# A change to a kernel

A Trainium2 kernel in Tile. Each change is traced through the code before it is run; then its result is given, and at the end why.

## The inputs

From the reference program:

~~~python
D_MODEL = 1024
BATCH = 1
SEQ = 1024
DEPTH = 1
CHUNK = 64
D_SSM = D_MODEL // 2
SSM_GROUP = 16
N_GROUPS = D_SSM // SSM_GROUP
STATE = 64
N_HEADS = 8
HEAD_DIM = 64
D_ATTN = N_HEADS * HEAD_DIM
D_IN = D_SSM + 3 * D_ATTN
D_FF = 4 * D_MODEL
Q_BLOCK = 128
EPS = 1e-6
DT_MIN = 1e-3
DT_MAX = 1e-1
kernel_name = "hybrid_s5_stickbreaking_gated_block"
_drawn_inputs = setup_inputs
def setup_inputs(seed: int = 0) -> dict:
    key = jax.random.key(seed)
    ks = jax.random.split(key, 22)
    f32 = jnp.float32
    def nrm(k, shape, scale):
        return jax.random.normal(k, shape, f32) * scale
    x = nrm(ks[0], (BATCH, SEQ, D_MODEL), 1.0)
    norm_mix = 1.0 + nrm(ks[1], (DEPTH, D_MODEL), 0.02)
    w_in = nrm(ks[2], (DEPTH, D_MODEL, D_IN), D_MODEL ** -0.5)
    A_re = -0.5 + nrm(ks[3], (DEPTH, N_GROUPS, STATE), 0.01)
    A_im = jnp.pi * jnp.arange(STATE, dtype=f32) + nrm(ks[4], (DEPTH, N_GROUPS, STATE), 0.01)
    log_dt = jax.random.uniform(ks[5], (DEPTH, N_GROUPS), f32, math.log(DT_MIN), math.log(DT_MAX))
    B_re = nrm(ks[6], (DEPTH, N_GROUPS, STATE, SSM_GROUP), (2 * SSM_GROUP) ** -0.5)
    B_im = nrm(ks[7], (DEPTH, N_GROUPS, STATE, SSM_GROUP), (2 * SSM_GROUP) ** -0.5)
    C_re = nrm(ks[8], (DEPTH, N_GROUPS, SSM_GROUP, STATE), STATE ** -0.5)
    C_im = nrm(ks[9], (DEPTH, N_GROUPS, SSM_GROUP, STATE), STATE ** -0.5)
    D_skip = nrm(ks[10], (DEPTH, D_SSM), 1.0)
    w_glu = nrm(ks[11], (DEPTH, D_SSM, D_SSM), D_SSM ** -0.5)
    b_glu = nrm(ks[12], (DEPTH, D_SSM), 0.02)
    w_up_ssm = nrm(ks[13], (DEPTH, D_SSM, D_MODEL), D_SSM ** -0.5)
    w_up_attn = nrm(ks[14], (DEPTH, D_ATTN, D_MODEL), D_ATTN ** -0.5)
    w_gate = nrm(ks[15], (DEPTH, D_MODEL, 2 * D_MODEL), D_MODEL ** -0.5)
    b_gate = nrm(ks[16], (DEPTH, 2 * D_MODEL), 0.02)
    w_out = nrm(ks[17], (DEPTH, D_MODEL, D_MODEL), D_MODEL ** -0.5)
    norm_mlp = 1.0 + nrm(ks[18], (DEPTH, D_MODEL), 0.02)
    w_ff1 = nrm(ks[19], (DEPTH, D_MODEL, D_FF), D_MODEL ** -0.5)
    w_ff2 = nrm(ks[20], (DEPTH, D_FF, D_MODEL), D_FF ** -0.5)
    norm_final = 1.0 + nrm(ks[21], (D_MODEL,), 0.02)
    return {"x": x, "norm_mix": norm_mix, "w_in": w_in, "A_re": A_re, "A_im": A_im,
            "log_dt": log_dt, "B_re": B_re, "B_im": B_im, "C_re": C_re, "C_im": C_im,
            "D_skip": D_skip, "w_glu": w_glu, "b_glu": b_glu, "w_up_ssm": w_up_ssm,
            "w_up_attn": w_up_attn, "w_gate": w_gate, "b_gate": b_gate, "w_out": w_out,
            "norm_mlp": norm_mlp, "w_ff1": w_ff1, "w_ff2": w_ff2, "norm_final": norm_final}
def setup_inputs(seed=0):
    import zlib
    import numpy as np
    out = dict(_drawn_inputs(seed))
    spreads = {}
    factors = {'norm_mix': 5.266,
     'A_re': 200.0,
     'A_im': 79.128,
     'log_dt': 81.368,
     'B_re': 157.36,
     'B_im': 155.744,
     'C_re': 155.568,
     'C_im': 160.472,
     'b_glu': 29.336,
     'b_gate': 8.0,
     'norm_mlp': 3.335,
     'norm_final': 21.186}
    for name, (base, spread) in spreads.items():
        noise = np.random.default_rng([zlib.crc32(name.encode()), seed]).standard_normal(out[name].shape)
        drawn = base * np.exp(spread * noise) if base else spread * noise
        out[name] = __import__('jax').numpy.asarray(drawn.astype(out[name].dtype))
    for name, factor in factors.items():
        out[name] = (out[name] * factor).astype(out[name].dtype)
    return out
~~~

## The kernel

This version passes the check below. Parts that the changes do not touch are left out, as marked.

~~~python
import math
from contextlib import ExitStack
import concourse.bass as bass
import concourse.tile as tile
from concourse import mybir
from concourse._compat import with_exitstack
F32 = mybir.dt.float32
F32R = mybir.dt.float32r
BF16 = mybir.dt.bfloat16
I32 = mybir.dt.int32
AF = mybir.ActivationFunctionType
ALU = mybir.AluOpType
PSUM = bass.MemoryType.PSUM
P = 128
T = 1024
D = 1024
KB = D // P
TB = T // P
NH = 8
GP = 16
L = 8
EPS = 1e-6
MASKED = -1.0e30
MAGIC = 12582912.0
PREPARED = (0, 4, 5, 6)
GATES = list(range(16))
PLAIN = 1
BEFORE_Y = 18
SUMS_EACH = 1
BESIDE_Y = 4
LOADS = [(2, 3), (6, 0)]
ONACT = ()
TLO = (0, 1, 2, 3)
TTAG = ("a", "q", "a", "q")
ADDG = (1,)
SUMG = (3, 5, 6, 7)
SQA = (0, 2, 3, 4, 6)
LOV = (3,)
BETWEEN = ["", "", "", "", "", "0", "1", ""]
WOV = ()
WOR = ["raw", "raw", "raw", "q", "raw", "q", "raw", "q"]
WOA = (0, 1)
WOAT = (5, 6)
MGG = ()
LAGS = (6, 7)
SLOTS = {"raw": 2, "w": 6, "q": 3, "h": 8, "a": 24, "t": 2}
BANKS = {"mm": 2, "z": 3, "tr": 2, "av": 1}
@with_exitstack
def layer_kernel(ctx: ExitStack, tc: tile.TileContext, a, out):
    nc = tc.nc
    V, G, S, PE = nc.vector, nc.gpsimd, nc.scalar, nc.tensor
    cp = ctx.enter_context(tc.tile_pool(name="const", bufs=1))
    sb = ctx.enter_context(tc.tile_pool(name="slots", bufs=1))
    pp = ctx.enter_context(tc.tile_pool(name="psum", bufs=1, space=PSUM))
    dp = ctx.enter_context(tc.tile_pool(name="dram", bufs=1, space=bass.MemoryType.DRAM))
    count = [0]
    early = ExitStack()
    beside = dict.fromkeys(("e", "four"), early.enter_context(tc.tile_pool(name="early", bufs=1)))
    beside = {"e": (beside["e"], 2), "four": (beside["four"], 1)}
    def stored(x, queue):
        count[0] += 1
        d = dp.tile([P, 1024], F32, tag=f"dram{count[0]}", name=f"dram{count[0]}")
        queue.dma_start(d, x)
        return d
    def load(src, tag):
        x = slot(tag)
        nc.sync.dma_start(x, src)
        return x
    def slot(tag, dtype=F32, cols=1024):
        count[0] += 1
        pool, bufs = beside.get(tag) or (sb, SLOTS[tag])
        return pool.tile([P, cols], dtype, tag=tag, bufs=bufs, name=f"{tag}{count[0]}")
    places = [0, None]
    def place():
        if places[1] is None:
            places[1] = slot("four", cols=4096)
        places[0] += 1
        o = (places[0] - 1) % 4 * 1024
        return places[1][:, o:o + 1024]
    def bank(tag, dtype=F32):
        count[0] += 1
        return pp.tile([P, 512], dtype, tag=tag, bufs=BANKS[tag], name=f"{tag}{count[0]}")
    def f32(x):
        return x.bitcast(F32)
    iext = cp.tile([P, 15, 16], F32, name="iext")
    G.memset(iext, 0.0)
    G.affine_select(out=iext[:, 0:8, :].rearrange("p a b -> p (a b)"),
                    in_=iext[:, 0:8, :].rearrange("p a b -> p (a b)"),
                    compare_op=ALU.not_equal, fill=1.0, base=0, pattern=[[-1, P]], channel_multiplier=1)
    iflat = iext.rearrange("p a b -> p (a b)")
    ident = iflat[:, 0:P]
    identb = cp.tile([P, P], BF16, name="identb")
    V.tensor_copy(identb, ident)
    maskb = cp.tile([P, P], BF16, name="maskb")
    G.memset(maskb, 0.0)
    G.affine_select(out=maskb, in_=maskb, compare_op=ALU.is_gt, fill=MASKED, base=0, pattern=[[-1, P]],
                    channel_multiplier=1)
    vec = cp.tile([P, 36], F32, name="vec")
    ones = cp.tile([P, 1], F32, name="ones")
    V.memset(ones, 1.0)
    S.activation(ones, ones, AF.Sqrt)
    def load_w(src, tag="w"):
        return split_w(load(src, "raw"), tag)
    def split_w(raw, tag="w"):
        hi, lo = slot(tag, F32R), slot(tag, F32R)
        S.activation(hi, raw, AF.Copy)
        G.tensor_tensor(lo, raw, f32(hi), op=ALU.subtract)
        return hi, lo
    def ts(o, x, s1, op0, s2=None, op1=None, eng=None):
        if op1 is None:
            (eng or V).tensor_scalar(o, x, s1, None, op0=op0)
        else:
            (eng or V).tensor_scalar(o, x, s1, s2, op0=op0, op1=op1)
    def tt(o, x, y, op, eng=None):
        (eng or V).tensor_tensor(o, x, y, op=op)
    def stt(o, x, s, y, op0, op1):
        V.scalar_tensor_tensor(o, x, s, y, op0=op0, op1=op1)
    def mm3(ps, lh, rh, first, last, step=None):
        PE.matmul(ps, lhsT=lh[0], rhs=rh[0], start=first, stop=False)
        if step:
            step()
        PE.matmul(ps, lhsT=lh[0], rhs=rh[1], start=False, stop=False)
        if step:
            step()
        PE.matmul(ps, lhsT=lh[1], rhs=rh[0], start=False, stop=last)
    def at(x, *idx):
        return tuple(y[idx] for y in x)
    def project_T(wt, act, nkb, half, tag, off=0):
        ps = bank(tag)
        ht = slice(half * 512, half * 512 + 512)
        for kb in range(nkb):
            ws = slice(off + kb * P, off + kb * P + P)
            mm3(ps, at(wt, slice(None), ws), at(act[kb], slice(None), ht), kb == 0, kb == nkb - 1)
        return ps
    stat = cp.tile([P, 8, 8], F32, name="stat")
    def rstd_of(tb, n):
        ss, m, s, y, t = (stat[:, i, tb:tb + n] for i in range(5))
        V.tensor_scalar(m, ss, 1.0 / D, EPS, op0=ALU.mult, op1=ALU.add)
        S.activation(s, m, AF.Sqrt)
        V.reciprocal(y, s)
        V.tensor_tensor(t, y, y, op=ALU.mult)
        V.tensor_tensor(t, t, m, op=ALU.mult)
        V.tensor_scalar(t, t, -0.5, 1.5, op0=ALU.mult, op1=ALU.add)
        V.tensor_tensor(y, y, t, op=ALU.mult)
        return y
    def square_sum(nat, tb, junk, on_act):
        ss = stat[:, 0, tb:tb + 1]
        if on_act:
            S.activation(junk, nat, AF.Square, accum_out=ss)
        else:
            V.scalar_tensor_tensor(junk, nat, 1.0, nat, op0=ALU.mult, op1=ALU.mult, accum_out=ss)
    def normed(nat, tb, tag):
        ys = [slot(tag) for _ in nat]
        for i, (x, y) in enumerate(zip(nat, ys)):
            square_sum(x, tb + i, y, i == 0 or tb % 4 == 0)
        r = rstd_of(tb, len(nat))
        for i, (x, y) in enumerate(zip(nat, ys)):
            V.tensor_scalar(y, x, r[:, i:i + 1], None, op0=ALU.mult)
        return ys
    def transposed(ys, tb, write, pairs=((0, 1), (2, 3), (4, 5), (6, 7))):
        n = len(ys)
        for kbs in pairs:
            ps = bank("tr")
            for j in range(2):
                for i in range(n):
                    PE.transpose(ps[:, (n * j + i) * P:(n * j + i + 1) * P], ys[i][:, kbs[j] * P:(kbs[j] + 1) * P],
                                 ident)
            write(kbs, tb, [ps[:, j * n * P:(j + 1) * n * P] for j in range(2)])
    def gain(gcol, kb):
        return vec[:, gcol + kb:gcol + kb + 1]
    def split_into(dst, gcol):
        def write(kbs, tb, parts):
            for kb, pj in zip(kbs, parts):
                hi, lo = dst(kb, tb)
                S.activation(hi, pj, AF.Copy, scale=gain(gcol, kb))
                V.scalar_tensor_tensor(lo, pj, gain(gcol, kb), f32(hi), op0=ALU.mult, op1=ALU.subtract)
        return write
    uT = [(slot("a", F32R), slot("a", F32R)) for _ in range(KB)]
    nc.scalar.dma_start(vec, a["vec"])
    pk, sm = slot("h"), slot("h")
    xs, raw_w = [], []
    def load_in(n):
        for tb in range(len(xs), len(xs) + n):
            x = place() if tb < 4 else slot("e" if tb < 6 else "t")
            nc.sync.dma_start(x, a["x"][tb * P:(tb + 1) * P, :])
            xs.append(x)
    for n, m in LOADS:
        load_in(n)
        for j in range(len(raw_w), len(raw_w) + m):
            raw_w.append(load(a["wqkv"][4 * j], "raw" if j < 2 else "q"))
    nc.sync.dma_start(sm[:, 0:48], a["ssm_v"])
    last_norm = [None]
    def norm_in(tb):
        for i in range(2):
            square_sum(xs[tb + i], tb + i, slot("w"), tb + i in SQA)
        r = rstd_of(tb, 2)
        for i in range(2):
            last_norm[0] = V.tensor_scalar(xs[tb + i], xs[tb + i], r[:, i:i + 1], None, op0=ALU.mult)
    def turn_in(kb, tb, n):
        ps = bank(("tr", "tr", "z", "z", "av")[kb % 5])[:, 0:n * P]
        for i in range(n):
            PE.transpose(ps[:, i * P:(i + 1) * P], xs[tb + i][:, kb * P:(kb + 1) * P], ident)
        hi, lo = at(uT[kb], slice(None), slice(tb * P, (tb + n) * P))
        S.activation(hi, ps, AF.Copy, scale=gain(0, kb))
        V.scalar_tensor_tensor(lo, ps, gain(0, kb), f32(hi), op0=ALU.mult, op1=ALU.subtract)
# ... lines 206 to 214 left out
    def raw_out(r, ps, half):
        S.activation(r[:, half * 512:half * 512 + 512], ps, AF.Copy)
# ... lines 217 to 235 left out
    for j, (r, wt) in enumerate(zip(raws, raw_w)):
        raw_out(r, project_T(wt, uT, KB, 1, "mm"), 1)
        raw_of[j, 0] = stored(r, nc.sync)
    nc.sync.dma_start(pk, a["ssm_bc"])
    gates = {}
    for m in GATES[0:PLAIN]:
        wt, g = load_w(a["wgate"][m], "a"), slot("raw")
        for half in range(2):
            ps = project_T(wt, uT, KB, half, "mm")
            S.activation(g[:, half * 512:half * 512 + 512], ps, AF.Sigmoid, bias=vec[:, 16 + m:17 + m])
        gates[m] = stored(g, nc.sync)
    pkv = pk.rearrange("p (f g c) -> p f g c", f=4, g=GP)
    b_re, b_im, c_re, c_im = (pkv[:, i] for i in range(4))
    nsm = [0]
    def small(n=1):
        i = nsm[0]
        nsm[0] += n
        x = sm[:, i * 16:(i + n) * 16]
        return x if n == 1 else x.rearrange("p (n c) -> p n c", n=n)
    with tc.issue_after(last_norm[0].ins):
        pv = small(3)
        lre, lim, ldt = pv[:, 0], pv[:, 1], pv[:, 2]
        def rounded(x, scale):
            n = small()
            ts(n, x, scale, ALU.mult)
            ts(n, n, MAGIC, ALU.add)
            ts(n, n, MAGIC, ALU.subtract)
            return n
        def horner(z, coef):
            q = small()
            ts(q, z, coef[-1], ALU.mult)
            for c in coef[-2::-1]:
                stt(q, q, c, z, ALU.add, ALU.mult)
            return q
# ... lines 270 to 309 left out
        stt(st, sh, 2.0, ch, ALU.mult, ALU.mult)
        wr, t1, t2 = small(), small(), small()
        pr = small(10)
        pr = [pr[:, i] for i in range(10)]
        apm = small(20).rearrange("p (l r) g -> p l r g", r=2)
        tt(t1, er, cm1, ALU.mult)
        tt(wr, em1, t1, ALU.add)
        tt(pr[0], er, t1, ALU.add)
        def set_im(l, writer):
            writer(apm[:, l, 1])
            ts(apm[:, l, 0], apm[:, l, 1], -1.0, ALU.mult)
        set_im(0, lambda o: tt(o, er, st, ALU.mult))
        wi = apm[:, 0, 1]
        for l in range(1, 10):
            ar, ai = pr[l - 1], apm[:, l - 1, 1]
            tt(t1, ar, ar, ALU.mult)
            tt(t2, ai, ai, ALU.mult)
            tt(pr[l], t1, t2, ALU.subtract)
            set_im(l, lambda o: stt(o, ar, 2.0, ai, ALU.mult, ALU.mult))
        den, cfr, cfi = small(), small(), small()
        tt(t1, lre, lre, ALU.mult)
        tt(t2, lim, lim, ALU.mult)
        tt(den, t1, t2, ALU.add)
        V.reciprocal(den, den)
        tt(t1, wr, lre, ALU.mult)
        tt(t2, wi, lim, ALU.mult)
        tt(cfr, t1, t2, ALU.add)
        tt(cfr, cfr, den, ALU.mult)
        tt(t1, wi, lre, ALU.mult)
        tt(t2, wr, lim, ALU.mult)
        tt(cfi, t1, t2, ALU.subtract)
        tt(cfi, cfi, den, ALU.mult)
    cbd = slot("h")
# ... lines 343 to 354 left out
    def bc(x, gs, n):
        return x[:, gs].unsqueeze(2).unsqueeze(3).to_broadcast([P, gs.stop - gs.start, n, 16])
    def tmps(m, n, second):
        w = m * n * 16
        o = 512 if second else 0
        o2 = 512 if w > 256 else o + w
        return [tmp[:, i:i + w].rearrange("p (g n c) -> p g n c", g=m, n=n) for i in (o, o2)]
    def cmul(dr, di, sr, si, ar, ai, m, n, conj):
        ta, tb = tmps(m, n, conj)
        tt(ta, sr, ar, ALU.mult)
        tt(tb, si, ai, ALU.mult)
        tt(dr, ta, tb, ALU.add if conj else ALU.subtract)
        tt(ta, si, ar, ALU.mult)
        tt(tb, sr, ai, ALU.mult)
        tt(di, ta, tb, ALU.subtract if conj else ALU.add)
# ... lines 370 to 373 left out
    for l in range(3):
        n = 1 << l
        src, dst = slice(8 - n, 8), slice(8 - 2 * n, 8 - n)
        m = min(GP, 32 // n)
        for g in range(0, GP, m):
            gs = slice(g, g + m)
            cmul(av[:, 0, gs, dst], av[:, 1, gs, dst], av[:, 0, gs, src], av[:, 1, gs, src],
                 bc(pr[l], gs, n), bc(apm[:, l, 1], gs, n), m, n, False)
    aqv = four.rearrange("p (r g x) -> p r g x", r=2, g=GP)
    aqs = [aqv[:, :, q * 4:q * 4 + 4] for q in range(4)]
    lh, rh = slice(0, 512), slice(512, 1024)
    u_of = {n: [at(uT[k + 4 * (n > 1)], slice(None), rh if n == 3 else lh) for k in range(4)] for n in (1, 2, 3)}
    u_of.update({n: [None] * 4 for n in (4, 5, 6, 7)})
    def differences(k):
# ... lines 388 to 393 left out
        tt(g[:, lh], g[:, lh], g[:, rh], ALU.subtract)
        yield
        for n, x, tag in ((6, g[:, rh], "hwwa"), (7, f[:, rh], "hwwa"), (4, g[:, lh], "hwwq"), (5, f[:, lh], "")):
            if n == 5:
                yield
            if n == 5:
                hi, lo = at(uT[k], slice(None), rh)
# ... lines 401 to 406 left out
    def advance(x, n):
        for _ in range(n):
            next(x, None)
    apart = [differences(k) for k in range(4)]
    advance(apart[3], 2)
    advance(apart[0], 2)
    for q in range(4):
# ... lines 414 to 419 left out
        for l in range(3):
            n = 1 << l
            src, dst = slice(0, n), slice(n, 2 * n)
            cmul(cv[:, :, 0, dst], cv[:, :, 1, dst], cv[:, :, 0, src], cv[:, :, 1, src],
                 bc(pr[l], gq, n), bc(apm[:, l, 1], gq, n), 4, n, True)
        cst.append(stored(cq, nc.sync))
    def state_weights(q):
        bq = slot("e")
        for gh in range(2):
            ps = bank("z")
            for i in range(2):
                for r in range(2):
                    j = i * 2 + r
                    PE.transpose(ps[:, j * P:(j + 1) * P], aqs[q][:, r, gh * 2 + i], ident)
            S.activation(bq[:, gh * 512:(gh + 1) * 512], ps, AF.Copy)
        bst.append(bq.rearrange("p (g r x) -> p g r x", g=4, r=2))
    cb2 = cbd.rearrange("p (g r x) -> p g r x", g=GP, r=2)
    kc = dsk
    def lag(i):
        g, r = i // 2, i % 2
        PE.matmul(lag_ps[:, g * 32:g * 32 + 32], lhsT=aqs[g // 4][:, r, g % 4], rhs=cb2[:, g, r],
                  start=r == 0, stop=r == 1)
# ... lines 442 to 444 left out
    for s in range(L):
        ps = bank("mm")
        for kb in range(KB):
            step = (lambda: lag(next(lags))) if s in LAGS else None
            mm3(ps, at(uT[kb], slice(None), slice(s, T, L)),
                at(wss[kb // 2], slice(None), slice((kb % 2) * 512, (kb % 2) * 512 + 512)), kb == 0, kb == KB - 1, step)
# ... lines 451 to 459 left out
    for q in range(4):
        x = slot("a")
        for gh in range(2):
# ... lines 463 to 465 left out
            S.activation(x[:, gh * 512:(gh + 1) * 512], ps, AF.Copy)
        xq.append(stored(x, nc.sync))
        sv = states[:, :, q * 4:q * 4 + 4]
        V.memset(sv[:, :, :, 0:1], 0.0)
# ... lines 470 to 479 left out
    def pipelined(items, ahead):
        for i in range(len(items) + ahead):
            if i < len(items):
                items[i][0]()
            if i >= ahead:
                items[i - ahead][1]()
                yield
    def projected(blocks):
        st = {}
        src = [a["wgate"][p] if j == "g" else a["wqkv"][4 * j + p] for j, p in blocks]
        def keep(i):
            (j, p), r = blocks[i], st["r"][i]
            if j == "g":
                S.activation(r, r, AF.Sigmoid, bias=vec[:, 16 + p:17 + p])
                gates[p] = stored(r, nc.sync)
            else:
                raw_of[j, p] = stored(r, nc.sync)
        def operands(n):
            if n == 1:
                st["a"] = [load(x, "raw") for x in src]
            a11, a12, a21, a22 = (x[:, o] for x in st["a"] for o in (lh, rh))
            if n == 5:
# ... lines 502 to 544 left out
    def prefix_sums():
        for l, first in [(l, (2 << l) - 1) for l in range(7)] + [(l, (3 << l) - 1) for l in range(5, -1, -1)]:
# ... lines 547 to 550 left out
            for g in range(0, GP, m):
                gs = slice(g, g + m)
                dst = states[:, :, gs, first:first + (n - 1) * gap + 1:gap]
                src = states[:, :, gs, src0:src0 + (n - 1) * gap + 1:gap]
                ta, tb = (x[:, 0:2 * m * n].rearrange("p (r g k) -> p r g k", r=2, g=m) for x in tree)
                tt(ta, src, pr[l + 3][:, gs].unsqueeze(1).unsqueeze(3).to_broadcast([P, 2, m, n]), ALU.mult)
                tt(tb, src[:, ::-1], apm[:, l + 3, :, gs].unsqueeze(3).to_broadcast([P, 2, m, n]), ALU.mult)
                tt(dst, dst, ta, ALU.add)
                tt(dst, dst, tb, ALU.add)
                yield
    yT = []
    def ssm_y(q):
        c, x, tq = load(cst[q], "h"), load(xq[q], "t"), slot("t")
        tv = tq.rearrange("p (g t c) -> p t g c", g=8, t=L)
        for tb in range(2):
# ... lines 566 to 593 left out
        for th in range(2):
# ... lines 595 to 597 left out
            S.activation(rv[:, th * 4:th * 4 + 4], ps.rearrange("p (t k) -> p t k", t=4), AF.Copy)
        yT.append(stored(r, nc.sync))
    rest = [(j, p) for p in range(1, 4) for j in range(3)] + [("g", m) for m in GATES[PLAIN:]]
    fill = pipelined([x for i in range(0, len(rest), 2) for x in projected(rest[i:i + 2])], 2)
# ... lines 602 to 604 left out
    for n in range(BEFORE_Y):
        next(fill)
        for _ in range(SUMS_EACH):
            next(sums, None)
    for _ in sums:
        pass
    for q in range(4):
        ssm_y(q)
        for _ in range(BESIDE_Y):
            next(fill)
    def split(x, tag):
        hi, lo = slot(tag, F32R), slot(tag, F32R)
        S.activation(hi, x, AF.Copy)
        V.tensor_tensor(lo, x, f32(hi), op=ALU.subtract)
        return hi, lo
    ya, heads, coming_in = [], {}, {}
    half_of = [slice(0, 64), slice(64, 128)]
    def head_in(p):
        coming_in[p] = [load(raw_of[j, p], tag) for j, tag in enumerate("hhq")]
    def converted(p):
        q, k, v = coming_in[p]
        vt = slot("h")
        for th in range(2):
            ps = bank("tr")
            for i in range(4):
                j = th * 4 + i
                PE.transpose(ps[:, i * P:(i + 1) * P], v[:, j * P:(j + 1) * P], ident)
            S.activation(vt[:, th * 512:(th + 1) * 512], ps, AF.Copy)
        heads[p] = q, k, vt
    def weights(p, i, ws):
# ... lines 635 to 646 left out
        for lo, hi in chunks:
# ... lines 648 to 658 left out
            for b, f in bf:
# ... lines 660 to 662 left out
                tt(b[:, lo:lo + n], b[:, lo:lo + n], f[:, lo + 1:lo + 1 + n], ALU.mult, V)
            yield
    sums_of, turns = [None], [0, None]
    def attended(p, i, ws):
        vt = heads[p][2]
        wts = {}
        def turned(jp):
            blocks = [(j, e) for j in range(2 * jp, min(2 * jp + 2, i + 1)) for e in range(2)]
            ps = bank("tr")
            for n, (j, e) in enumerate(blocks):
                PE.transpose(ps[:, n * P:(n + 1) * P], ws[e][:, j * P:(j + 1) * P], ident)
            w = len(blocks) * P
            if turns[0] % 2 == 0:
                turns[1] = slot("t")
            wt = turns[1][:, turns[0] % 2 * 512:turns[0] % 2 * 512 + 512]
            turns[0] += 1
            S.activation(wt[:, 0:w], ps[:, 0:w], AF.Copy)
            wts[jp] = wt
        def product(jp):
# ... lines 682 to 690 left out
            if jp == 0 and i % 4 == 3:
# ... lines 692 to 694 left out
                if p < 3 and i == 7:
                    ya[p] = stored(ya[p], nc.sync)
        return [(lambda jp=jp: turned(jp), lambda jp=jp: product(jp)) for jp in range(i // 2, -1, -1)]
    units = [(p, i) for p in range(4) for i in range(TB)]
    early.close()
    beside = {"e": (ctx.enter_context(tc.tile_pool(name="late", bufs=1)), 6)}
# ... lines 701 to 705 left out
    late = []
# ... lines 707 to 709 left out
    for k, (p, i) in enumerate(units):
# ... lines 711 to 715 left out
        coming = weights(*units[k + 1], ws_next) if k + 1 < len(units) else iter(())
        next(coming, None)
        steps = attended(p, i, ws)
        teams = [steps[n:n + 1] for n in range(0, len(steps), 1)]
        here = left * share[k + 1] // share[-1] - left * share[k] // share[-1]
        for n, team in enumerate(teams):
            for turned, _ in team:
                turned()
            for _ in range(here * (n + 1) // len(teams) - here * n // len(teams)):
                next(fill, None)
            for product in late:
                product()
            late = [x for _, x in team]
            next(coming, None)
        for _ in coming:
            pass
# ... lines 732 to 736 left out
    def gated(fb, y, wup, m, tag):
        if fb % 2 == 0:
            ups[0] = load_w(a[wup][fb // 2])
        g, o = load(gates[m], "q"), slot(tag)
        for half in range(2):
            ht = slice(half * 512, half * 512 + 512)
            pu = project_T(ups[0], y, 4, half, "z", off=(fb % 2) * 512)
            tt(o[:, ht], pu, g[:, ht], ALU.mult)
        return o
    ups = [None]
    yT = [load(y, "a") for y in yT]
    ysp = [split(x, "a") for x in yT]
    sig = []
    for m in range(4):
        if m % 2 == 0:
            wt = load_w(a["wglu"][m // 2])
        o = slot("a")
        for half in range(2):
            ht = slice(half * 512, half * 512 + 512)
            ps = project_T(wt, ysp, 4, half, "mm", off=(m % 2) * 512)
            S.activation(o[:, ht], ps, AF.Sigmoid, bias=vec[:, 32 + m:33 + m])
        sig.append(o)
    ys = []
    for m in range(4):
        tt(sig[m], sig[m], yT[m], ALU.mult)
        ys.append(split(sig[m], "h"))
    yap = [split(load(x, "t") if p < 3 else x, "a") for p, x in enumerate(ya)]
    m1 = [gated(fb, ys, "wups", fb, "e" if fb < 4 else "a") for fb in range(KB)]
    wo, mg = [], []
    def load_wo(kb):
        raw = load(a["wout"][kb], WOR[kb])
        wo.append([slot("a" if kb in WOA else "w", F32R), slot("a", F32R)])
        for fh, x in enumerate(wo[kb]):
            y = raw[:, fh * 512:fh * 512 + 512]
            S.activation(x[:, 0:512], y, AF.Copy)
            tt(x[:, 512:1024], y, f32(x[:, 0:512]), ALU.subtract, V if kb in WOV else G)
    for fb in range(KB):
        o = gated(fb, yap, "wupa", KB + fb, "q")
        tt(o, o, m1[fb], ALU.add, G if fb in MGG else V)
        mg.append([])
        for half, tag in ((0, "eeeeeett"[fb]), (1, "a")):
            x, y = slot(tag, F32R), o[:, half * 512:half * 512 + 512]
            S.activation(x[:, 0:512], y, AF.Copy)
            tt(x[:, 512:1024], y, f32(x[:, 0:512]), ALU.subtract)
            mg[fb].append(x)
        for _ in range(WOAT.count(fb)):
            load_wo(len(wo))
    hs = []
    while len(wo) < KB:
        load_wo(len(wo))
    def load_x(tb, tag):
        x = slot(tag)
        nc.sync.dma_start(x, a["x"][tb * P:(tb + 1) * P, :])
        hs.append(x)
    def out_proj(tbs, steps={}, fhs=(0, 1), tags=("mm", "mm", "z", "z")):
        parts = [(tb, fh, bank(tag)) for (tb, fh), tag in zip([(tb, fh) for tb in tbs for fh in fhs], tags)]
        for kb in range(KB):
            for tb, fh, ps in parts:
                x, o, y = mg[kb][tb // 4], tb % 4 * P, wo[kb][fh]
                mm3(ps, (x[:, o:o + P], x[:, 512 + o:512 + o + P]), (y[:, 0:512], y[:, 512:1024]), kb == 0, kb == KB - 1)
            if kb in steps:
                steps[kb]()
        for tb, fh, ps in parts:
            o = hs[tb][:, fh * 512:fh * 512 + 512]
            tt(o, ps, o, ALU.add)
    NC = 16
    NS = 7
    cut = [slot("a" if kb < 6 else "h", F32R) for kb in range(KB)]
    b_of = {1: cut[0:4], 2: cut[4:8], 3: [], 4: [], 5: [], 6: [], 7: []}
    def halves(x, o, n=256):
        return x[:, o:o + n], x[:, 512 + o:512 + o + n]
    def first_half(tb):
        transposed(normed(hs[tb:tb + 2], tb, "q"), tb, split_into(lambda kb, t: halves(cut[kb], t * P), 8))
    def second_half(kbs, tb, parts):
        o, m = (tb - 4) * P, parts[0].shape[-1]
        k = kbs[0]
        if tb == 4:
            for i, n in enumerate((5, 7, 6, 3, 4)):
                b_of[n].append(slot("waaa"[k] if 5 * k + i < 16 else "te"[i % 2], F32R))
        f, t = slot("e"), slot("e")
        f4 = [f[:, i * m:i * m + m] for i in range(4)]
        t4 = [t[:, i * m:i * m + m] for i in range(4)]
        for i, j in ((0, k), (3, k + 4)):
            hi, lo = halves(cut[j], o, m)
            tt(f4[i], f32(hi), f32(lo), ALU.add, G)
        S.activation(f4[1], parts[0], AF.Copy, scale=gain(8, k))
        S.activation(f4[2], parts[1], AF.Copy, scale=gain(8, k + 4))
        tt(t[:, 0:2 * m], f[:, m:3 * m], f[:, 0:2 * m], ALU.subtract)
        tt(t4[2], f4[2], t4[0], ALU.subtract)
        tt(t4[3], f4[3], t4[2], ALU.subtract)
        for n, x, eng in ((3, f4[2], G), (5, t4[0], V), (7, t4[1], G), (6, t4[2], V), (4, t4[3], V)):
            hi, lo = halves(b_of[n][k], o, m)
            S.activation(hi, x, AF.Copy)
            tt(lo, x, f32(hi), ALU.subtract, eng)
    def load_ff1(c, j, tag=None):
        return load(a["wff1"][2 * c + j], tag or ("raw" if c % 2 == 0 else "e"))
    banks8 = ["z", "mm", "tr", "z", "mm", "tr", "z", "av"]
    nb = [0]
    def next_bank():
        nb[0] += 1
        return bank(banks8[nb[0] % 8])
    def ff1(c, raw, tag="q"):
        st = {}
        eng = V if c < 2 else G
        def sum_a(n):
            k1 = raw[0]
            a11, a12 = k1[:, lh], k1[:, rh]
            if n in (1, 2):
                return a11 if n == 1 else a12
            a21, a22 = raw[1][:, lh], raw[1][:, rh]
            if n == 4:
                return a22
            if n == 5:
                st["s"] = slot("e")
            s, t = st["s"][:, lh], st["s"][:, rh]
            if n == 5:
                tt(s, a21, a22, ALU.add, eng)
                tt(t, s, a11, ALU.subtract, eng)
            elif n == 7:
                tt(s, a11, a21, ALU.subtract, eng)
            elif n == 3:
                tt(t, a12, t, ALU.subtract, eng)
            return {5: s, 6: t, 7: s, 3: t}[n]
        def square(x, i):
            if c == NC - 1:
                S.activation(x, x, AF.Relu)
                S.activation(x, x, AF.Square)
            else:
                stt(x, x, 0.0, x, ALU.max, ALU.mult)
            hid[c][i] = stored(x, nc.scalar)
        def parts(n, tag="a"):
            x = sum_a(n)
            w = slot(tag, F32R)
            S.activation(w[:, lh], x, AF.Copy)
            tt(w[:, rh], x, f32(w[:, lh]), ALU.subtract, V if n in (1, 4) or c < 2 else G)
            st[n] = w
        def begin(n, tag_ps=None):
            st["ps", n] = bank(tag_ps) if tag_ps else next_bank()
        def step(n, kb):
            w, y = st[n], b_of[n][kb]
            ks = slice(kb * P, kb * P + P)
            mm3(st["ps", n], (w[:, lh][:, ks], w[:, rh][:, ks]), (y[:, lh], y[:, rh]), kb == 0, kb == 3)
        def finish(n):
            ps = st["ps", n]
            if n == 1:
                st["r"] = [slot(tag)]
            if n == 5:
                st["r"].append(slot("q"))
            r1, r2 = st["r"][0], st["r"][-1]
            c11, c21, c12, c22 = r1[:, lh], r1[:, rh], r2[:, lh], r2[:, rh]
            if n == 1:
                S.activation(c11, ps, AF.Copy)
                S.activation(c21, ps, AF.Copy)
            elif n == 2:
                tt(c11, ps, c11, ALU.add)
            elif n == 5:
                S.activation(c22, ps, AF.Copy)
            elif n == 6:
                tt(c12, ps, c21, ALU.add)
            elif n == 7:
                tt(c21, ps, c12, ALU.add)
                tt(c12, c12, c22, ALU.add)
                tt(c22, c22, c21, ALU.add)
            elif n == 3:
                tt(c12, ps, c12, ALU.add)
                square(r2, 1)
            elif n == 4:
                tt(c21, ps, c21, ALU.add)
                square(r1, 0)
        def product(n, tag_ps=None):
            begin(n, tag_ps)
            for kb in range(4):
                step(n, kb)
            finish(n)
        return parts, product, begin, step, finish
    hid = [[None, None] for _ in range(NC)]
    for tb in range(6):
        load_x(tb, "h")
    ys = {}
    def rest():
        ys[4] = normed(hs[4:6], 4, "q")
        load_x(6, "a")
        load_x(7, "a")
    def second(tb, *ks):
        return lambda: transposed(ys[tb], tb, second_half, [(k, k + 4) for k in ks])
    out_proj((0, 1))
    out_proj((2, 3), {2: lambda: first_half(0)})
    f1 = [ff1(0, [load_ff1(0, j, "raw") for j in range(2)], "a")]
    out_proj((4, 5), {2: lambda: first_half(2)})
    for n, tag in ((1, "t"), (2, "t"), (5, "q"), (6, "e")):
        f1[0][0](n, tag)
    out_proj((6, 7), {0: rest}, (0,))
    raws = [load_ff1(1, 0, "w")]
    f1.append(ff1(1, raws, "a"))
    def more():
        second(4, 3)()
        for n in (1, 2):
            f1[1][0](n)
    out_proj((6, 7), {0: second(4, 0), 3: second(4, 1), 5: second(4, 2), 7: more}, (1,), ("z", "z"))
    ys[6] = normed(hs[6:8], 6, "q")
    f1[0][0](7)
    second(6, 0, 1)()
    second(6, 2, 3)()
    for c in range(2):
        for n in (1, 2):
            f1[c][1](n, ("mm", "z")[n - 1])
    raws.append(load_ff1(1, 1))
    for n, tag in ((5, "mm"), (6, "z"), (7, "z")):
        f1[0][2](n, tag)
    for kb in range(4):
        for n in (5, 6, 7):
            f1[0][3](n, kb)
    for n in (5, 6, 7):
        f1[0][4](n)
    def ff1_item(c, n):
        def operands():
            if c == len(f1):
                f1.append(ff1(c, [load_ff1(c, j) for j in range(2)]))
            f1[c][0](n)
        return operands, lambda: f1[c][1](n)
    ready, halves_ready = {}, []
    def prepared():
        x, y, z = slot("e"), slot("e"), slot("w")
        def to(t, src):
            nc.sync.dma_start(t, src)
        for g in PREPARED:
            b11, b12, b21, b22 = (a["wff2"][4 * g + j] for j in range(4))
            to(x, b11)
            to(y, b12)
            yield 3
            to(z, b22)
            tt(x, y, x, ALU.subtract)
            yield 1
            t1 = stored(x, nc.sync)
            yield 1
            tt(y, z, y, ALU.subtract)
            yield 1
            t3 = stored(y, nc.sync)
            tt(z, z, x, ALU.subtract)
            yield 2
            to(y, b21)
            t2 = stored(z, nc.sync)
            yield 3
            tt(y, y, z, ALU.subtract)
            yield 1
            ready[g] = t1, t2, t3, stored(y, nc.sync)
            yield 3
        for t, j in ((x, 0), (y, 1)):
            to(t, a["wff2"][4 * NS + j])
        yield 3
        tt(z[:, lh], x[:, rh], x[:, lh], ALU.subtract)
        tt(x[:, lh], y[:, rh], x[:, rh], ALU.subtract)
        yield 1
        tt(z[:, rh], y[:, rh], z[:, lh], ALU.subtract)
        yield 1
        halves_ready.append(stored(z, nc.sync))
        tt(x[:, rh], y[:, lh], z[:, rh], ALU.subtract)
        yield 1
        halves_ready.append(stored(x, nc.sync))
    coming_t, at_step = prepared(), 9
    for i, _ in enumerate(pipelined([ff1_item(c, n) for c in range(NC) for n in ((3, 4), (5, 6, 7, 3, 4), (1, 2, 5, 6, 7, 3, 4))[min(c, 2)]], 2)):
        if i >= at_step:
            at_step = i + next(coming_t, 1)
    for _ in coming_t:
        pass
    def split_half(x, n, tag, eng):
        if n == 512:
            o = slot(tag, F32R)
            hi, lo = o[:, lh], o[:, rh]
        else:
            hi, lo = slot(tag, F32R), slot(tag, F32R)
        S.activation(hi, x, AF.Copy)
        eng.tensor_tensor(lo, x, f32(hi), op=ALU.subtract)
        return hi, lo
    accs = {n: [slot("a"), slot("a")] for n in (1, 5, 6)}
    def acc_of(n, r):
        if n in accs:
            return accs[n][r // 2][:, (r % 2) * 512:(r % 2) * 512 + 512]
        return {2: hs[r][:, lh], 3: hs[r][:, rh], 4: hs[4 + r][:, lh], 7: hs[4 + r][:, rh]}[n]
    def ff2(first, parts):
        sts = [{} for _ in parts]
        def sums(n, st, nk, qa, qb, ts):
            a11, a12, a21, a22 = qa
            b11, b12, b21, b22 = qb
            if ts and n == 5:
                if nk == 1:
                    st["s"], st["s3"] = (slot("q")[:, i * 512:i * 512 + 512] for i in range(2))
                else:
                    st["s"], st["s3"] = slot("raw"), slot("t")
                    ts[1], ts[2] = load(ts[1], "raw"), load(ts[2], "t")
            if ts and n in (3, 4, 5, 6, 7):
                s = st["s"]
                if n == 5:
                    tt(s, a21, a22, ALU.add)
                elif n == 6:
                    tt(s, s, a11, ALU.subtract)
                elif n == 3:
                    tt(s, a12, s, ALU.subtract)
                elif n == 7:
                    s = st["s3"]
                    tt(s, a11, a21, ALU.subtract)
                if nk == 2 and n == (3 if len(parts) == 1 else 7):
                    ts[3] = load(ts[3], "raw")
                return (a22 if n == 4 else s), {5: ts[0], 6: ts[1], 3: b22, 7: ts[2], 4: ts[3]}[n]
            if n == 5:
                x = [slot("raw" if nk == 2 else "q") for _ in range(2)]
                y = [slot("t") for _ in range(2)] if nk == 2 else x
                st["s"], st["t"] = (i[:, 0:nk * 512] for i in x)
                st["s3"], st["t3"] = (i[:, 1024 - nk * 512:] for i in y)
            if n in (1, 2):
                return {1: (a11, b11), 2: (a12, b21)}[n]
            if n == 7:
                s, t = st["s3"], st["t3"]
                tt(s, a11, a21, ALU.subtract)
                tt(t, b22, b12, ALU.subtract, G)
                return s, t
            s, t = st["s"], st["t"]
            if n == 5:
                tt(s, a21, a22, ALU.add)
                tt(t, b12, b11, ALU.subtract, G)
                return s, t
            if n == 6:
                tt(s, s, a11, ALU.subtract)
                tt(t, b22, t, ALU.subtract, G)
                return s, t
            if n == 3:
                tt(s, a12, s, ALU.subtract)
                return s, b22
            tt(t, b21, t, ALU.subtract, G)
            return a22, t
        ops = {}
        def operands(n):
            ops[n] = []
            for st, (nk, qa, qb, ts) in zip(sts, parts):
                x, y = sums(n, st, nk, qa, qb, ts)
                xa, yb = split_half(x, nk * 512, "w", V), split_half(y, nk * 512, "e", G)
                ops[n] += [(xa, yb, k * 512) for k in range(nk)]
        def product(n):
            for r in range(4):
                ps = next_bank()
                for i, (xa, yb, o) in enumerate(ops[n]):
                    mm3(ps, at(xa, slice(None), slice(o + r * P, o + (r + 1) * P)),
                        at(yb, slice(None), slice(o, o + 512)), i == 0, i == len(ops[n]) - 1)
                o = acc_of(n, r)
                if first and n in accs:
                    S.activation(o, ps, AF.Copy)
                else:
                    tt(o, ps, o, ALU.add)
        return operands, product
    def load_ff2(g):
        at_a, at_b = [hid[2 * g + j // 2][j % 2] for j in (0, 2, 1, 3)], [a["wff2"][4 * g + j] for j in range(4)]
        qa, qb, ts = [None] * 4, [None] * 4, list(ready.get(g, ()))
        for i, j in ((2, 1), (3, 0), (0, 3), (1, 2)):
            qa[i] = load(at_a[i], "a")
            if ts and j == 1:
                ts[0] = load(ts[0], "a")
            else:
                qb[j] = load(at_b[j], "a")
        parts = [(2, qa, qb, ts)]
        if g == NS - 1:
            ha, hb = (load(hid[NC - 2][j], "a") for j in range(2))
            w1, w2 = (load(a["wff2"][4 * NS + j], "a") for j in range(2))
            parts.append((1, [ha[:, lh], ha[:, rh], hb[:, lh], hb[:, rh]], [w1[:, lh], w1[:, rh], w2[:, lh], w2[:, rh]],
                          [x[:, h] for x in (load(y, "a") for y in halves_ready) for h in (lh, rh)]))
        return parts
    for r in range(4):
        tt(acc_of(4, r), acc_of(4, r), acc_of(7, r), ALU.subtract)
    groups = []
    def ff2_item(g, n):
        def operands():
            while len(groups) < min(g + 2, NS):
                k = len(groups)
                groups.append(ff2(k == 0, load_ff2(k)))
            groups[g][0](n)
        return operands, lambda: groups[g][1](n)
    gf = slot("q")
    nc.sync.dma_start(gf, a["gfin"].partition_broadcast(P))
    last, wt = [], []
    def sums_of_products(rs):
        for r in rs:
            p1, p5, p6 = (acc_of(n, r) for n in (1, 5, 6))
            tt(p6, p6, p1, ALU.add)
            tt(acc_of(2, r), acc_of(2, r), p1, ALU.add, G)
            tt(p5, p5, p6, ALU.add)
            tt(p6, p6, acc_of(7, r), ALU.add)
            tt(acc_of(7, r), acc_of(7, r), p5, ALU.add)
            tt(acc_of(3, r), acc_of(3, r), p5, ALU.add, G)
            tt(acc_of(4, r), acc_of(4, r), p6, ALU.add)
    def last_parts():
        res = [load(hid[NC - 1][j], "a") for j in range(2)]
        wt.extend(load_w(a["wff2"][4 * NS + 2 + j], "e") for j in range(2))
        last.extend(split_half(x, 1024, "a", V) for x in res)
    steps = [ff2_item(g, n) for g in range(NS) for n in ((5, 1, 6, 3, 7, 2, 4) if g < NS - 1 else (5, 1, 6, 7, 3, 4, 2))]
    steps.insert(-3, (lambda: None, lambda: sums_of_products((0, 1))))
    steps.insert(-2, (lambda: None, lambda: sums_of_products((2, 3))))
    for _ in pipelined(steps + [(last_parts, lambda: None)], 2):
        pass
    def scaled(tb, o, sums):
        h = hs[tb]
        m, s, y, t = (stat[:, 4 + i, tb:tb + 1] for i in range(4))
        ts(m, sums[0], 1.0 / D, ALU.mult, EPS, ALU.add)
        for x in sums[1:]:
            stt(m, x, 1.0 / D, m, ALU.mult, ALU.add)
        S.activation(s, m, AF.Sqrt)
        V.reciprocal(y, s)
        stt(t, y, y, m, ALU.mult, ALU.mult)
        ts(t, t, -0.5, ALU.mult, 1.5, ALU.add)
        tt(y, y, t, ALU.mult)
        S.activation(o[:, lh], h[:, lh], AF.Copy, scale=y)
        if tb in ONACT:
            S.activation(o[:, rh], h[:, rh], AF.Copy, scale=y)
        else:
            stt(o[:, rh], h[:, rh], y, gf[:, rh], ALU.mult, ALU.mult)
        nc.sync.dma_start(out[tb * P:(tb + 1) * P, lh], o[:, lh])
        nc.sync.dma_start(out[tb * P:(tb + 1) * P, rh], o[:, rh])
    for tb in (0, 4, 1, 5, 2, 6, 3, 7):
        o = slot("a")
        h = hs[tb]
        sums = []
        for f0, f1 in ((0, 512), (512, 1024)) if tb != 7 else ((0, 512), (512, 768), (768, 1024)):
            ft = slice(f0, f1)
            ps = next_bank()[:, 0:f1 - f0]
            for j in range(2):
                mm3(ps, at(last[tb // 4], slice(None), slice(j * 512 + tb % 4 * P, j * 512 + tb % 4 * P + P)),
                    at(wt[j], slice(None), ft), j == 0, j == 1)
            tt(h[:, ft], ps, h[:, ft], ALU.add)
            sums.append(stat[:, len(sums), tb:tb + 1])
            S.activation(o[:, ft], h[:, ft], AF.Square, accum_out=sums[-1])
            if f0 == 0 or tb in ONACT:
                tt(h[:, ft], h[:, ft], gf[:, ft], ALU.mult, G)
        scaled(tb, o, sums)
def lay(np, i):
    c = np.ascontiguousarray
    def tiles(w):
        k, m = w.shape
        return c(w.reshape(k // P, P, m // P, P).transpose(2, 1, 0, 3).reshape(m // P, P, k))
    def tiles2(w):
        t = tiles(w)
        return c(t.reshape(t.shape[0] // 2, 2, P, t.shape[2]).transpose(0, 2, 1, 3).reshape(t.shape[0] // 2, P, -1))
    def cols(v):
        return v.reshape(-1, P).T
    def pair(v):
        return v.reshape(GP, 2, 64, -1).transpose(1, 2, 0, 3).reshape(P, -1)
    w_in, w2 = i["w_in"][0], i["w_ff2"][0]
    ldt = np.broadcast_to(i["log_dt"][0][:, None], (32, 64))
    return {
# ... lines 1183 to 1198 left out
        "wff1": tiles(i["w_ff1"][0]),
        "wff2": c(np.concatenate([w2[0:28 * P].reshape(7, 2, 2, P, 2, 512).transpose(0, 1, 4, 3, 2, 5)
                                  .reshape(28, P, D), w2[28 * P:].reshape(4, P, D)], 0)),
    }
def kernel(**inputs):
# ... lines 1204 to 1208 left out
    aps = {k: nc.dram_tensor(k, list(v.shape), mybir.dt.from_np(v.dtype), kind="ExternalInput").ap()
           for k, v in arrays.items()}
    out = nc.dram_tensor("out", [T, D], F32, kind="ExternalOutput").ap()
    with tile.TileContext(nc) as tc:
        layer_kernel(tc, aps, out)
    r = run_bass_kernel_spmd(nc, [arrays], core_ids=[0])
    return r.results[0]["out"].reshape(1, T, D)
~~~

## The check

Each version is built for the chip and then run in the instruction-level simulator with its race detector on. The run must end, and the outputs must be finite and agree with the reference within bounds. A version can fail by a data race, a semaphore race, a deadlock, NaN or inf, wrong values, a read of memory that it has not written, or a refusal by the build. The simulator fills memory that was never written with NaN and refuses most reads of bytes that still belong to an earlier tile. Tile gives a tile its slot at its first write; tiles of one tag take their slots in the order in which the code first writes them, while other ready work may be reordered; a deadlock over slots is found when the kernel is built.

## Change 1, to the kernel above

~~~diff
--- before.py
+++ after.py
@@ -910,6 +910,8 @@
             finish(n)
         return parts, product, begin, step, finish
     hid = [[None, None] for _ in range(NC)]
+    def last_of(eng):
+        return next(i for i in reversed(nc.cur_bb.bb.instructions) if i.engine == eng.engine)
     for tb in range(6):
         load_x(tb, "h")
     ys = {}
@@ -959,41 +961,47 @@
         x, y, z = slot("e"), slot("e"), slot("w")
         def to(t, src):
             nc.sync.dma_start(t, src)
+        def less(o, p, q):
+            with tc.issue_after(last_of(V)):
+                tt(o, p, q, ALU.subtract)
+        with tc.issue_after(last_of(G)):
+            for t in (x, y, z):
+                G.memset(t[:, 0:1], 0.0)
         for g in PREPARED:
             b11, b12, b21, b22 = (a["wff2"][4 * g + j] for j in range(4))
             to(x, b11)
             to(y, b12)
             yield 3
             to(z, b22)
-            tt(x, y, x, ALU.subtract)
+            less(x, y, x)
             yield 1
             t1 = stored(x, nc.sync)
             yield 1
-            tt(y, z, y, ALU.subtract)
+            less(y, z, y)
             yield 1
             t3 = stored(y, nc.sync)
-            tt(z, z, x, ALU.subtract)
+            less(z, z, x)
             yield 2
             to(y, b21)
             t2 = stored(z, nc.sync)
             yield 3
-            tt(y, y, z, ALU.subtract)
+            less(y, y, z)
             yield 1
             ready[g] = t1, t2, t3, stored(y, nc.sync)
             yield 3
         for t, j in ((x, 0), (y, 1)):
             to(t, a["wff2"][4 * NS + j])
         yield 3
-        tt(z[:, lh], x[:, rh], x[:, lh], ALU.subtract)
-        tt(x[:, lh], y[:, rh], x[:, rh], ALU.subtract)
+        less(z[:, lh], x[:, rh], x[:, lh])
+        less(x[:, lh], y[:, rh], x[:, rh])
         yield 1
-        tt(z[:, rh], y[:, rh], z[:, lh], ALU.subtract)
+        less(z[:, rh], y[:, rh], z[:, lh])
         yield 1
         halves_ready.append(stored(z, nc.sync))
-        tt(x[:, rh], y[:, lh], z[:, rh], ALU.subtract)
+        less(x[:, rh], y[:, lh], z[:, rh])
         yield 1
         halves_ready.append(stored(x, nc.sync))
-    coming_t, at_step = prepared(), 9
+    coming_t, at_step = prepared(), 16
     for i, _ in enumerate(pipelined([ff1_item(c, n) for c in range(NC) for n in ((3, 4), (5, 6, 7, 3, 4), (1, 2, 5, 6, 7, 3, 4))[min(c, 2)]], 2)):
         if i >= at_step:
             at_step = i + next(coming_t, 1)
~~~

### Trace

1. The diff, in order.
- `last_of(eng)`: finds the most recent traced instruction of one engine.
- `less`: wraps each V subtraction of `prepared()` in `tc.issue_after(last_of(V))`.
- Three G memsets of column 0 of `x`, `y` (tag "e") and `z` (tag "w"), placed behind the last G instruction.
- Eight `tt(..., ALU.subtract)` calls become `less(...)`, with the same operands.
- `at_step` goes from 9 to 16. No shape, PSUM bank, DRAM tile or hand semaphore changes.

2. Operands of `less`. Take `tt(x, y, x, ALU.subtract)` against `less(x, y, x)`: the body is `tt(o, p, q, ALU.subtract)`, so o=x, p=y, q=x. The half forms map the same way, for example `less(z[:, lh], x[:, rh], x[:, lh])`. Values are unchanged.

3. Memsets. They are F32 SBUF writes of a [128,1] slice on G, which GPSIMD may do. The next writers, `to(x, b11)`, `to(y, b12)` and `to(z, b22)`, cover whole tiles before any read, so the zeros never reach a result. The memset-then-DMA write order on the same tile is tracked by Tile. Nothing unwritten is read.

4. Does the move from 9 to 16 leave `ready[g]` or `halves_ready` late? One g yields 3+1+1+1+2+3+1+3 = 15; four make 60; the tail adds 3+1+1+1. `for _ in coming_t: pass` drains the rest before ff2 is traced. In trace order this closes.

5. Slots of "e" come next. The pool is `late` with 6 buffers. Could it be larger in the lines left out after it? SLOTS sums to 2+6+3+8+24+2 = 45 tiles of 4096 bytes = 184320. Six more give 24576, total 208896. Constants: iext 960, identb 256, maskb 256, vec 144, ones 4, stat 256 = 1876 before padding, so 210772. The usable size is about 208 KiB. A seventh "e" tile needs 4096 and only about 2,000 remain. Six stands.

6. Long-lived "e" tiles in the ff1 phase. `slot("waaa"[k] if 5 * k + i < 16 else "te"[i % 2], F32R)`: k=0 takes five "w", k=1 and 2 take ten "a", k=3 takes "a" for i=0, then e, t, e, t. So `b_of[7][3]` and `b_of[3][3]` hold two "e" slots, read by `step` in every chunk up to c=15. Four "e" slots rotate. The five "w" tiles leave one slot for `z`, once `raws[0]` of c=1 is done.

7. Demand per chunk. An even c from 2 takes one "e": `st["s"] = slot("e")` at n=5. An odd c from 3 takes three: two raws by `load_ff1` and `s`. `tt(s, a21, a22)` and `tt(t, s, a11)` read both raws while writing `s`, so all three live together. With `x` and `y` live, the total is 2+2+3 = 7, one above six.

8. That disagrees with the passing code, so it must be resolved. There `x` and `y` are first written ahead of c=3's raws, and `s` of c=3 waits for one of them to be released. The work of `prepared()` is only sync DMAs, V subtractions on wff2 data and stores; it uses nothing from ff1. With other ready work allowed to be reordered, all of it can run ahead while `s` waits. `x` and `y` are then released and `s` gets its slot. No cycle exists before the change.

9. Do the new edges take away that freedom? Per `issue_after`, each `less` must follow the V instruction that was last traced at that point. Items: 0-1 are c0, 2-6 c1, 7-13 c2, 14-20 c3, 21-27 c4, 28-34 c5. At yield i, operands up to i+2 and products up to i are traced.

10. First trip, i=16. Operands through item 18 are traced, so c=3's two raws and `s` (item 16) precede `x`. Occupancy is 2+3 = 5, and `x` takes the sixth. `y` waits for a raw or `s` of c=3, last read at items 19 and 20. Does the memset of `y` block the G work of item 19? The edge puts the memset after earlier G work, not later G work behind the memset, so item 19 may go first. It closes: c=3 no longer conflicts, which is what 16 obtains.

11. Trips of g=0: `less(x, y, x)` at i=19, `less(y, z, y)` at 21, `less(z, z, x)` at 22, `less(y, y, z)` at 27. At i=27 the last V instruction belongs to product 27 (c=4, n=4). c=4 needs one "e" for `s`: 2+2+1 = 5. All of these can be satisfied.

12. Middle trip: chunk 5. Its raws are traced with item 28 (i=26) and its `s` with item 30 (i=28). `s` of c=4 must free its slot for the second raw, and does after item 26. Occupancy is then b_of 2, `x`, `y`, two raws = 6. `s` of c=5 can take only a slot of `x` or `y`, since the raws cannot be released before `tt(s, a21, a22)` and `tt(t, s, a11)` read them.

13. When can `x` or `y` be released? Only after their last accessors. Group g=4 starts at i=31 with `to(x, b11)` into the same tiles; its first `less(x, y, x)` is traced at i=34. The last V instruction then comes from `finish(4)` of c=5: the `stt(x, x, 0.0, x, ALU.max, ALU.mult)` on `r1`. It follows `tt(c21, ps, c21)`, where c21 carries `tt(c21, ps, c12)` of n=7, whose bank comes from matmuls on `st[7]`, made from `s` of c=5.

14. The cycle: `less(x, y, x)` of g=4 follows the V square of c=5; that needs `s` of c=5; that needs a slot of `x` or `y`; both are accessed by this `less` and later ones. Could tag order let another tile help? Later "e" tiles come after `s` in first-write order. Could `z` or "w" help? It is another tag. No schedule breaks the cycle.

15. Last trip: the tail's subtractions trace around i=79 to 81, behind V work of c=12, so the pair is pinned far past chunk 5. The remaining stores carry no new hazard: Tile's dependencies order each store against the overwrite that follows.

16. Ranking. Values, memory initialisation and operand rules hold up in steps 2 and 3. The circular wait is certain on every schedule, and is a slot deadlock found when the kernel is built, before any simulation. Left-out lines do not bear on it, since step 5 bounds the pool. The remaining doubt is whether `last_of` returns the object that `issue_after` expects. Forecast: deadlock.

Verdict before the run: it deadlocks (chance of passing: 8 in 100).

### Result

The version deadlocked.

~~~text
DeadlockException: Deadlock detected!
Tile e1218_7437 (needed by I-7438, InstTensorTensor from kernel.py::115) is waiting for a slot of tag 'e' of pool 'late' (bufs=6); all of that tag's slots are held by e1091_6599, e1093_6601, e1179_7197, e1180_7198, e1210_7392, e1211_7394.
Tile raw1278_7830 (needed by I-7831, InstDMACopy from kernel.py::67) is waiting for a slot of tag 'raw' of pool 'slots' (bufs=2); all of that tag's slots are held by raw1232_7536, raw1233_7538.
Tile t1486_9066 (needed by I-9067, InstDMACopy from kernel.py::67) is waiting for a slot of tag 't' of pool 'slots' (bufs=2); all of that tag's slots are held by t1092_6600, t1094_6602.
If the tiles on a line above must be live at the same time, raise bufs= for their tag or give some of them another tag.
  line 1220, in kernel: with tile.TileContext(nc) as tc:
~~~

## Trying a fix

Steps 12 to 14 found it: e1218 is chunk 5's `s`; bufs=6 is filled by e1091 and e1093 of `b_of`, e1179 and e1180 (`x`, `y`), e1210 and e1211 (raws). The repair moves `x` to "a", which has five rotating slots and needs three here.

~~~diff
--- before.py
+++ after.py
@@ -959,5 +959,5 @@
     ready, halves_ready = {}, []
     def prepared():
-        x, y, z = slot("e"), slot("e"), slot("w")
+        x, y, z = slot("a"), slot("e"), slot("w")
         def to(t, src):
             nc.sync.dma_start(t, src)
~~~

An odd chunk now needs two `b_of` tiles, `y`, two raws and `s`: six of six "e" slots. In "a", six `cut`, two `hs` and eleven `b_of` tiles make 19; `x` and three operand tiles make 23 of 24. The pins point only to earlier work, and no pool grows. The risks are the exact fit in "e", a holder in a left-out line, and a fault that the deadlock hid. Chance of passing: 87 in 100.

The patched version passed the check.

The run confirms that with `x` under "a" the build finds slots for every tile and the outputs pass; the patched version was not run on a chip. The patch cures the fault and keeps every `less` edge, the memsets and `at_step` at 16. It gives up one of the five "a" slots that ff1's operand tiles rotate through. Moving `y` instead of `x` is another place to mend. How far the spare "a" slots are needed was not tested.

## Why change 1 failed

Two things decide it: `less` puts each subtraction behind the last traced V instruction, and a tile's slot returns only after the tile's last access. One pair `x`, `y` serves every group, so its release waits for that V work. The original kernel also kept one pair throughout, but its subtractions had no such edge and could run ahead of a tile that waited for a slot.

On a chip. The build stops while the instructions are being ordered, so no program exists and nothing reaches a chip.

The trace in hindsight. Steps 12 to 14 decided it, and they hold. The space sum of step 5 holds too: 208896 + 1876 = 210772, leaving about 2,000, so a seventh "e" slot does not fit beside the other tags as they stand. Step 10's view that chunk 3 closes is borne out, since `x` and `y` both hold slots and the blocked tile belongs to chunk 5. The result also settles step 16's doubt: what `last_of` returned was accepted. The patched version kept the edges and passed, so the edges alone do not deadlock this kernel; it took them together with the full tag.

To carry over. When ordering edges are added to work that keeps slots of a shared tag across many loop trips, count that tag's live tiles at each later trip and check whether the edge makes the holder's last access wait for work that needs one of those slots.
